# Output stores of a hand-synchronised ReLU row-sum kernel, with a selectable issuing queue

A Trainium2 kernel in Tile, reviewed for correctness before it was run.

## The reference

~~~python
import numpy as np
def setup_inputs():
    batch, seq, dim = 32, 512, 1024
    return {
        "x": np.random.randn(batch, seq, dim).astype(np.float32),
    }
def reference(x: np.ndarray) -> np.ndarray:
    relu_x = np.maximum(x, 0)
    return np.sum(relu_x, axis=-1).astype(np.float32)
import numpy as _np_drawn
_drawn = setup_inputs
def setup_inputs():
    _np_drawn.random.seed(223192317)
    return _drawn()
~~~

## The kernel before

This version passed the check below.

~~~python
import concourse.bass as bass
import concourse.tile as tile
from concourse import mybir
F32 = mybir.dt.float32
RELU = mybir.ActivationFunctionType.Relu
MAX, ADD = mybir.AluOpType.max, mybir.AluOpType.add
P = 128
ROWS = 16
NBUF = 3
TWO = [[16], [16], [8, 8], [8, 8], [8, 8], [7, 7], []]
ACT = [0, 0, 0, 0, 0, 2, 8]
DVE = [0, 0, 0, 0, 0, 0, 8]
TAIL = [8, 4]
HEAD, MIDDLE = 254, 518
LAST_DVE, LAST_ACT = 252, 151
MIDDLE_ACT, END_ACT = 214, 321
EARLY = 1
def kernel_body(tc: tile.TileContext, x: bass.AP, out: bass.AP):
    nc = tc.nc
    sems = Semaphores(tc)
    tc.close()
    tc.compile()
    nc.cur_bb = nc.bb_map[tc.start_bb_name]
    body = nc.cur_bb.bb.instructions
    ends = list(body)
    body.clear()
    n_stores = relu_sum(nc, sems, x, out)
    body.extend(ends)
    nc.cur_bb = nc.bb_map[tc.start_bb_name + "_end"]
    nc.cur_bb.bb.instructions.clear()
    nums = sorted(s.num for s in (*sems.loads, sems.act, sems.dve))
    cleared = range(nums[0], nums[-1] + 1)
    assert len(cleared) == len(nums)
    nc.sync.sem_clear(cleared)
    nc.sync.wait_ge(sems.stored, 16 * n_stores).then_inc(sems.stored, -16 * n_stores)
    open_without_barrier(tc, EARLY)
class Semaphores:
    def __init__(self, tc: tile.TileContext):
        n = len(TWO) + len(TAIL) + 4
        self.loads = [tc.alloc_semaphore(f"load{i}") for i in range(n)]
        self.act = tc.alloc_semaphore("act")
        self.dve = tc.alloc_semaphore("dve")
        self.end = self.loads[-1]
        self.stored = tc.alloc_semaphore("stored")
def relu_sum(nc, sems: Semaphores, x: bass.AP, out: bass.AP):
    x_flat = x.flatten_outer_dims()
    N, D = x_flat.shape
    NT = N // P
    NB = len(TWO)
    assert N == P * NT == P * ROWS * (NB + 1)
    assert sum(TAIL) == ROWS - 4
    assert HEAD + MIDDLE + LAST_DVE == D and HEAD == 2 + LAST_DVE
    bufs = [nc.alloc_sbuf_tensor(f"io{i}", [P, ROWS, D], F32) for i in range(NBUF)]
    res = nc.alloc_sbuf_tensor("res", [P, NT], F32)
    n_last = LAST_DVE + LAST_ACT
    last = nc.alloc_sbuf_tensor("last", [P, 2 + n_last + 2], F32)
    N1 = P * ROWS
    xf = x_flat[:N1].rearrange("(p m) d -> p m d", p=P)
    xv = x_flat[N1:].rearrange("(p m) d -> p m d", p=P)
    o_flat = out.rearrange("b s -> (b s)")
    of = o_flat[:N1].rearrange("(p m) -> p m", p=P)
    ov = o_flat[N1:].rearrange("(p m) -> p m", p=P)
    def rows(m, n):
        if m < ROWS:
            return xf[:, m : m + n, :]
        return xv[:, m - ROWS : m - ROWS + n, :]
    def sums(m, n):
        if m < ROWS:
            return of[:, m : m + n], res[:, m : m + n]
        return ov[:, m - ROWS : m - ROWS + n], res[:, m : m + n]
    n_load = n_act = n_dve = n_store = 0
    def load(dst, src, after=None):
        nonlocal n_load
        dma = nc.sync.dma_start(out=dst, in_=src)
        if after:
            dma.wait_op(sems.dve, after[1], "sem-ge")
        dma.then_inc(sems.loads[n_load], 16)
        n_load += 1
        return sems.loads[n_load - 1]
    def store(m, n, act, sem, count):
        nonlocal n_store
        dst, src = sums(m, n)
        if act:
            nc.sync.wait_ge(sems.act, act)
        nc.sync.dma_start(out=dst, in_=src).wait_op(sem, count, "sem-ge").then_inc(
            sems.stored, 16
        )
        n_store += 1
    def act_part(ap, accum_out, after):
        nc.scalar.activation(out=ap, in_=ap, func=RELU, accum_out=accum_out).wait_op(
            *after, "sem-ge"
        ).then_inc(sems.end, 1)
    def dve_part(ap, accum_out, after):
        i = nc.vector.tensor_scalar(
            out=ap,
            in0=ap,
            scalar1=0.0,
            scalar2=None,
            op0=MAX,
            op1=ADD,
            accum_out=accum_out,
        )
        if after is not None:
            i.wait_op(*after, "sem-ge")
        i.then_inc(sems.end, 1)
    def clamp(ap, loaded):
        nonlocal n_act
        if n_act == 0:
            nc.scalar.preload_act_table(RELU).wait_op(loaded, 16, "sem-ge")
            loaded = None
        i = nc.scalar.activation(out=ap, in_=ap, func=RELU)
        if loaded is not None:
            i.wait_op(loaded, 16, "sem-ge")
        i.then_inc(sems.act, 1)
        n_act += 1
    def total(ap, m, n):
        nonlocal n_dve
        nc.vector.tensor_reduce(
            out=res[:, m : m + n], in_=ap, axis=mybir.AxisListType.X, op=ADD
        ).wait_op(sems.act, n_act, "sem-ge").then_inc(sems.dve, 1)
        n_dve += 1
    def act_row(ap, accum_out, loaded):
        nonlocal n_act
        i = nc.scalar.activation(out=ap, in_=ap, func=RELU, accum_out=accum_out)
        if loaded is not None:
            i.wait_op(loaded, 16, "sem-ge")
        i.then_inc(sems.act, 1)
        n_act += 1
    def dve_row(ap, accum_out, loaded):
        nonlocal n_dve
        i = nc.vector.tensor_scalar(
            out=ap,
            in0=ap,
            scalar1=0.0,
            scalar2=None,
            op0=MAX,
            op1=ADD,
            accum_out=accum_out,
        )
        if loaded is not None:
            i.wait_op(loaded, 16, "sem-ge")
        i.then_inc(sems.dve, 1)
        n_dve += 1
    freed = []
    m = 0
    for j in range(NB):
        buf = bufs[j % NBUF]
        loaded = load(buf[:, :, :], rows(m, ROWS), j >= NBUF and freed[j - NBUF])
        c = 0
        act_waits = dve_waits = loaded
        for n in TWO[j]:
            clamp(buf[:, c : c + n, :], act_waits)
            total(buf[:, c : c + n, :], m + c, n)
            act_waits = None
            c += n
        for _ in range(ACT[j]):
            act_row(buf[:, c, :], res[:, m + c : m + c + 1], act_waits)
            act_waits = None
            c += 1
        for _ in range(DVE[j]):
            dve_row(buf[:, c, :], res[:, m + c : m + c + 1], dve_waits)
            dve_waits = None
            c += 1
        assert c == ROWS
        freed.append((n_act, n_dve))
        m += ROWS
    buf = bufs[NB % NBUF]
    c = 0
    for n in TAIL:
        loaded = load(
            buf[:, c : c + n, :], rows(m, n), None if c else freed[NB - NBUF]
        )
        for i in range(n):
            if i % 2 == 0 or (n == 8 and i == 7):
                act_row(buf[:, c, :], res[:, m : m + 1], loaded if i == 0 else None)
            else:
                dve_row(buf[:, c, :], res[:, m : m + 1], loaded if i == 1 else None)
            c += 1
            m += 1
    flat = buf[:, :, :].rearrange("p c d -> p (c d)")
    src = rows(m, 4).rearrange("p c d -> p (c d)")
    at = c * D
    head = 2 * D + HEAD
    middle = head + MIDDLE
    end = middle + n_last
    loaded = load(flat[:, at : at + head], src[:, :head])
    act_row(buf[:, c, :], res[:, m : m + 1], loaded)
    sums_act = n_act
    dve_row(buf[:, c + 1, :], res[:, m + 1 : m + 2], loaded)
    sums_dve = n_dve
    clamped = flat[:, at + 2 * D : at + head]
    nc.gpsimd.tensor_scalar(
        out=clamped, in0=clamped, scalar1=0.0, scalar2=None, op0=MAX
    ).wait_op(loaded, 16, "sem-ge").then_inc(sems.end, 1)
    for lo, hi, n, first, second in (
        (end, 4 * D, END_ACT, 2 + n_last, 3 + n_last),
        (head, middle, MIDDLE_ACT, 0, 1),
    ):
        loaded = load(flat[:, at + lo : at + hi], src[:, lo:hi])
        act_part(flat[:, at + lo : at + lo + n], last[:, first : first + 1], (loaded, 16))
        dve_part(flat[:, at + lo + n : at + hi], last[:, second : second + 1], (loaded, 16))
    loaded = load(last[:, 2 : 2 + n_last], src[:, middle:end])
    assert loaded is sems.end
    store(0, ROWS, freed[0][0], sems.dve, freed[0][1])
    store(ROWS, NT - ROWS - 2, sums_act, sems.dve, sums_dve)
    all_there = (sems.end, 16 + 5)
    nc.vector.scalar_tensor_tensor(
        out=clamped,
        in0=last[:, : 2 + LAST_DVE],
        scalar=0.0,
        in1=clamped,
        op0=MAX,
        op1=ADD,
        accum_out=res[:, NT - 2 : NT - 1],
    ).wait_op(*all_there, "sem-ge").then_inc(sems.end, 1)
    act_part(last[:, 2 + LAST_DVE :], res[:, NT - 1 : NT], all_there)
    store(NT - 2, 2, 0, sems.end, 16 + 5 + 2)
    return n_store
def open_without_barrier(tc: tile.TileContext, n_loads: int):
    SP = mybir.EngineType.SP
    blocks = tc.nc.main_func.blocks
    opening = blocks[0].instructions
    body = next(b for b in blocks if b.name == tc.start_bb_name).instructions
    for i in list(opening):
        if isinstance(i, (mybir.InstDrain, mybir.InstEventSemaphore)):
            opening.remove(i)
    loads = [i for i in body if i.engine == SP][:n_loads]
    for i in loads:
        assert isinstance(i, mybir.InstDMACopy)
        body.remove(i)
    at = next(n for n, i in enumerate(opening) if i.engine == SP)
    opening[at:at] = loads
_INS = ['x']
_OUTS = [((32, 512), 'float32')]
def kernel(**inputs):
    import numpy as _np
    import concourse.bacc as _bacc
    import concourse.tile as _tile
    from concourse import mybir as _mybir
    from concourse.bass_utils import run_bass_kernel_spmd as _run
    nc = _bacc.Bacc("TRN2", target_bir_lowering=False, num_devices=1)
    arrays, args = {}, []
    for name in _INS:
        a = _np.ascontiguousarray(inputs[name])
        if a.dtype.kind in "iu":
            a = a.astype(_np.int64)
        arrays[f"in_{name}_dram"] = a
        args.append(nc.dram_tensor(f"in_{name}_dram", a.shape, _mybir.dt.from_np(a.dtype), kind="ExternalInput").ap())
    for i, (shape, dtype) in enumerate(_OUTS):
        dt = _mybir.dt.from_np(_np.dtype(dtype))
        args.append(nc.dram_tensor(f"out_{i}_dram", shape, dt, kind="ExternalOutput").ap())
    with _tile.TileContext(nc) as tc:
        kernel_body(tc, *args)
    r = _run(nc, [arrays], core_ids=[0])
    got = tuple(r.results[0][f"out_{i}_dram"] for i in range(len(_OUTS)))
    return got[0]
~~~

## The change

The kernel clamps 16384 rows of 1024 floats at zero and sums each row. The work is split between ScalarE and VectorE under hand-placed semaphores, and the results leave in three stores. `store` gains a `queue` argument, and the last store, of two columns of `res`, is issued from the ScalarE queue instead of SP. ScalarE produces the last column itself, so it can issue that store right behind its own final activation while SP moves on to the closing instructions.

~~~diff
--- before.py
+++ after.py
@@ -76,14 +76,14 @@
             dma.wait_op(sems.dve, after[1], "sem-ge")
         dma.then_inc(sems.loads[n_load], 16)
         n_load += 1
         return sems.loads[n_load - 1]
-    def store(m, n, act, sem, count):
+    def store(m, n, act, sem, count, queue=nc.sync):
         nonlocal n_store
         dst, src = sums(m, n)
         if act:
             nc.sync.wait_ge(sems.act, act)
-        nc.sync.dma_start(out=dst, in_=src).wait_op(sem, count, "sem-ge").then_inc(
+        queue.dma_start(out=dst, in_=src).wait_op(sem, count, "sem-ge").then_inc(
             sems.stored, 16
         )
         n_store += 1
     def act_part(ap, accum_out, after):
@@ -213,9 +213,9 @@
         op1=ADD,
         accum_out=res[:, NT - 2 : NT - 1],
     ).wait_op(*all_there, "sem-ge").then_inc(sems.end, 1)
     act_part(last[:, 2 + LAST_DVE :], res[:, NT - 1 : NT], all_there)
-    store(NT - 2, 2, 0, sems.end, 16 + 5 + 2)
+    store(NT - 2, 2, 0, sems.end, 16 + 5 + 2, nc.scalar)
     return n_store
 def open_without_barrier(tc: tile.TileContext, n_loads: int):
     SP = mybir.EngineType.SP
     blocks = tc.nc.main_func.blocks
~~~

## The check

The check is the build for the chip, then a run in the instruction-level simulator with its race detector on. The run must end, and the outputs must be finite and agree with the reference within bounds. The ways it can end:

A. it passes
B. a data race: two accesses to the same memory (SBUF, PSUM or DRAM) that nothing orders, a PSUM bank conflict among them
C. a semaphore race: a wait that different increments can meet, or an increment or clear that is not ordered with a wait and can change what the wait sees
D. deadlock or hang: instructions wait on each other for ever, whether the build finds the cycle, the simulator stops, or the run times out
E. NaN or inf turns up in an output or on the way
F. wrong values: finite, but they differ from the reference by more than the check allows
G. a read of memory that was never written or still holds another tile's data, or an access out of bounds
H. the build refuses the kernel: no space, an operand or instruction that the hardware rules do not allow, or a check of the builder such as low-precision accumulation
I. the chip stops the program with an error

## The review, before the run

**The store itself.** `store(NT - 2, 2, 0, sems.end, 16 + 5 + 2, nc.scalar)` waits for 23 on `sems.end`. The increments are 16 from the `last` load, one from GpSimd, two from `act_part`, two from `dve_part`, one from `scalar_tensor_tensor` and one from the final `act_part`. That makes 23, so the wait needs every one of them. Both columns of `res` are therefore written before the DMA reads them. A plain fp32 copy from the ScalarE queue is a legal HWDGE transfer. With `act` equal to 0, the `nc.sync.wait_ge` inside `store` is skipped.

**Counts elsewhere.** There are 7 + 2 + 4 = 13 loads for 13 load semaphores, and `loaded is sems.end` still holds. `n_act` reaches 28 and `n_dve` reaches 24 at `sums_act` and `sums_dve`. Three stores give 48 on `sems.stored`. SP waits for the whole 48, so two queues incrementing that semaphore do no harm.

**Buffers, shapes and numerics.** These are unchanged. The column split 254 + 518 + 252 = 1024, the free counts in `freed`, and the two columns on each side of `last` are as in the version that passed. `open_without_barrier` still moves one SP load.

**The closing sequence deserves the least trust.** After the body, SP runs `nc.sync.sem_clear(cleared)` and only then `nc.sync.wait_ge(sems.stored, 16 * n_stores)`. `cleared` covers every load semaphore, including `sems.end`, as well as `act` and `dve`. The end block was emptied by `nc.cur_bb.bb.instructions.clear()`, so no barrier stands between the engines and the clear.

Before the change, SP's own last store waited for `sems.end >= 23`. SP is in order, so that wait kept the clear behind every increment of `sems.end` and, through those increments, behind every wait on the last loads. It was the only such edge.

Now the last thing SP waits for before the clear is the second store, at `act >= 28` and `dve >= 24`. Those values are reached when the two full rows of the head load are done. The following work is not ordered with the clear:

- GpSimd's wait on the head load and its increment of `sems.end`.
- The four waits of `act_part` and `dve_part` on `loads[10]` and `loads[11]`, and their four increments of `sems.end`.
- The DMA increments of `loads[10]`, `loads[11]` and `sems.end`.
- The two `all_there` waits for 21 and the ScalarE store's wait for 23.

**Timing.** ScalarE still has two partial activations and a final one to run when `act` reaches 28, and the final one needs the last load. SP only has to issue one DMA before it clears. The end piece alone is 873 columns on 128 partitions, about 447 KB, or over a microsecond at HBM rate, and the middle and last pieces follow it. The clear therefore comes well before the last wait is met.

GpSimd clamps only 254 columns, so its increment has probably landed by then. Once it is wiped, `sems.end` can reach at most 20 before the `all_there` waits for 21. VectorE, ScalarE and SP's wait on `stored` would then all stand for ever. A load semaphore that is already at 16 but not yet waited on can be lost in the same way.

**What shows first.** The hang is a consequence of the clear. With the race detector on, a clear with no happens-before edge to the waits and increments of `sems.end`, `loads[10]` and `loads[11]` should be reported when it executes or when the next increment lands. That precedes any finding that the engines have stopped. A deadlock report remains the second possibility, if the detector only judges waits that complete. No data race is needed to explain the failure, since the accesses to `res`, `last` and `buf` keep the waits that order them.

A: 3%, B: 3%, C: 72%, D: 18%, E: 0.5%, F: 1%, G: 1%, H: 1%, I: 0.5%

Forecast: C.

## The result

The version failed with a semaphore race.

~~~text
SemaphoreRace: SP (I-163) clears semaphore 109:load9 from 16 to 0 and is not ordered after Pool (I-148)'s wait for it >= 16, which this update can make false again: on hardware the wait may pass before that, after it, or never.
~~~

## The repair

A later version passed the same check. Against the failing version:

~~~diff
--- before.py
+++ after.py
@@ -42,6 +42,7 @@
         self.dve = tc.alloc_semaphore("dve")
         self.end = self.loads[-1]
         self.stored = tc.alloc_semaphore("stored")
+        self.issued = tc.alloc_semaphore("issued")
 def relu_sum(nc, sems: Semaphores, x: bass.AP, out: bass.AP):
     x_flat = x.flatten_outer_dims()
     N, D = x_flat.shape
@@ -77,12 +78,12 @@
         dma.then_inc(sems.loads[n_load], 16)
         n_load += 1
         return sems.loads[n_load - 1]
-    def store(m, n, act, sem, count, queue=nc.sync):
+    def store(m, n, act, sem, count):
         nonlocal n_store
         dst, src = sums(m, n)
         if act:
             nc.sync.wait_ge(sems.act, act)
-        queue.dma_start(out=dst, in_=src).wait_op(sem, count, "sem-ge").then_inc(
+        nc.sync.dma_start(out=dst, in_=src).wait_op(sem, count, "sem-ge").then_inc(
             sems.stored, 16
         )
         n_store += 1
@@ -214,8 +215,13 @@
         accum_out=res[:, NT - 2 : NT - 1],
     ).wait_op(*all_there, "sem-ge").then_inc(sems.end, 1)
     act_part(last[:, 2 + LAST_DVE :], res[:, NT - 1 : NT], all_there)
-    store(NT - 2, 2, 0, sems.end, 16 + 5 + 2, nc.scalar)
-    return n_store
+    dst, src = sums(NT - 2, 2)
+    nc.scalar.dma_start(out=dst, in_=src).wait_op(
+        sems.end, 16 + 5 + 2, "sem-ge"
+    ).then_inc(sems.stored, 16)
+    nc.scalar.sem_inc(sems.issued, 1)
+    nc.sync.wait_ge(sems.issued, 1).then_inc(sems.issued, -1)
+    return n_store + 1
 def open_without_barrier(tc: tile.TileContext, n_loads: int):
     SP = mybir.EngineType.SP
     blocks = tc.nc.main_func.blocks
~~~

## Which parts matter

Each of these was run through the same check:

- only the part of the repair at lines 45 to 45 (from `def relu_sum(nc, sems: Semaphores, x: bass.AP, out: bass.AP):`) of the failing version: failed with a semaphore race, as before
- only the part of the repair at lines 85 to 85 (from `queue.dma_start(out=dst, in_=src).wait_op(sem, count, "sem-ge").then_i`) of the failing version: passed the check

## Why

**The fault.** The last store moved from SP to ScalarE: `store(NT - 2, 2, 0, sems.end, 16 + 5 + 2, nc.scalar)`. In the version that passed, SP itself waited there for `sems.end` to reach 23. All increments together make 23: 16 from the `last` load, one from GpSimd, four from the partial pieces, and two from the final pair. That wait therefore placed everything SP did next behind every engine's last work.

What SP does next is `nc.sync.sem_clear(cleared)`, over every load semaphore, `act` and `dve`. Only after it comes `nc.sync.wait_ge(sems.stored, 16 * n_stores)`, which is too late to order the clear. The end block was emptied, so no barrier stands in between.

After the change, SP's last waits before the clear belong to the second store: `act` at 28 and `dve` at 24.

**How the message comes about.** Loads 0 to 6 fill the seven blocks and loads 7 and 8 serve `TAIL`, so load 9 is the head load. Three instructions wait for it:
- `act_row` on ScalarE raises `act` to 28, so SP's wait covers it.
- `dve_row` on VectorE raises `dve` to 24, so SP's wait covers it.
- `nc.gpsimd.tensor_scalar` reports only to `sems.end`, which SP no longer waits for.

The third is the Pool wait in the message. The semaphore stood at 16, so the load had landed, but nothing puts Pool's wait before SP's reset to 0. The waits on loads 10, 11 and `sems.end` are unordered with the clear in the same way. Load 9 being the lowest-numbered of these fits its being named first, though the message does not say so.

**The repair.** The last store stays on ScalarE and waits for 23. Behind it comes `nc.scalar.sem_inc(sems.issued, 1)`. SP then executes `nc.sync.wait_ge(sems.issued, 1)` before the clear. The path runs from Pool's wait through its increment of `sems.end`, the store's wait for 23, and `issued`, to the clear. This restores the lost edge, so it is a cure. The `.then_inc(sems.issued, -1)` returns the semaphore to zero, since it is outside `cleared`. `return n_store + 1` keeps the total at three stores and 48.

**What the parts show.** Allocating `issued` alone failed as before, because nothing used it. Changing `queue.dma_start` to `nc.sync.dma_start` alone passed. The `nc.scalar` argument is then ignored, the store returns to SP, and SP's own wait for 23 orders the clear again. That cures the fault by undoing the move.

In the full repair that line is not what orders the clear, because both stores still made through `store` used SP anyway. The signature change is tidying. Keeping the `queue` argument and adding only the `issued` handshake was not run.

**Not settled.** The message does not show whether the run would have gone on to hang.

## On a chip

It can do harm on a chip: the Trainium skill's "Trainium Architecture — The Big Picture" states that engines run in parallel and synchronise only through semaphores, and the code has none between the last work and SP's clear. A clear that removes any increment of `sems.end` before the `all_there` waits pass leaves the target of 21 or 23 out of reach, so ScalarE never issues the store and SP waits on `stored` for ever. This rests on the code's counts and the tool's wording "after it, or never"; no chip run is shown.

## The review in hindsight

The review was right. What decided it was asking what SP still waits for before `sem_clear` once its wait for 23 is gone. It found only `act >= 28` and `dve >= 24`, and then listed the work that those two counts do not cover, with GpSimd's wait on the head load first. That is exactly the wait the tool named.

There is one small flaw. The paragraph on what shows first names "`sems.end`, `loads[10]` and `loads[11]`" as what the detector should report and leaves out the head load, although the review's own list held Pool's wait on it. The remark that GpSimd's "increment has probably landed by then" serves the timing argument and does not order that wait. Probable timing is not an ordering, and the detector judged the missing edge.

## What to carry to other kernels

When an instruction with a wait moves to another engine's queue, list everything that stood behind that wait on the old queue, above all semaphore clears at the end of the kernel. For each cleared semaphore, check that every wait on it and every increment of it, those of DMAs included, has a path to the clear; two waits out of three are not enough. If the move is wanted, the order has to be handed back, here with a semaphore raised after the moved DMA's wait and awaited before the clear. Check that the semaphore cannot rise before the moved wait has passed. Where it must also show that an engine instruction has completed, the Trainium skill's "PSUM — Partial Sum Buffer" states that a sequencer instruction behind an engine instruction waits only for its dispatch, so there the increment can go on the engine instruction itself or on a drain behind it.
